# A change to a kernel

A Trainium2 kernel in raw Bass. Each change is traced through the code before it is run; then its result is given, and at the end why.

## The inputs

From the reference program:

~~~python
D_MODEL = 1024
BATCH = 1
SEQ = 512
DEPTH = 1
CHUNK = 64
GMLP_BLOCK = 128
GMLP_GROUPS = 4
GMLP_WIDTH = D_MODEL
GMLP_GROUP_DIM = GMLP_WIDTH // GMLP_GROUPS
SB_HEADS = 16
SB_HEAD_DIM = 64
SB_WIDTH = SB_HEADS * SB_HEAD_DIM
SB_QBLOCK = 128
D_FF = 2816
N_BRANCHES = 2
D_IN = 2 * GMLP_WIDTH + 3 * SB_WIDTH + N_BRANCHES * D_MODEL
EPS = 1e-6
HEAD_DIM = 64
N_SWA_HEADS = 8
N_SWA_KV = 2
WINDOW = 128
BLOCK = 128
N_DSA_HEADS = 4
N_IDX_HEADS = 4
IDX_DIM = 64
TOPK_MAX = 256
N_MEM_HEADS = 4
MEM_LEN = 256
N_BRANCH = 3
D_FF_2 = 4 * D_MODEL
ROPE_THETA = 10000.0
SWA_WIDTH = N_SWA_HEADS * HEAD_DIM
SWA_KV_WIDTH = N_SWA_KV * HEAD_DIM
DSA_WIDTH = N_DSA_HEADS * HEAD_DIM
MEM_WIDTH = N_MEM_HEADS * HEAD_DIM
IN_SPLITS = (SWA_WIDTH, SWA_KV_WIDTH, SWA_KV_WIDTH,
             DSA_WIDTH, HEAD_DIM, HEAD_DIM,
             N_IDX_HEADS * IDX_DIM, IDX_DIM, N_IDX_HEADS,
             MEM_WIDTH, N_BRANCH * D_MODEL)
D_IN_2 = sum(IN_SPLITS)
_drawn_inputs = setup_inputs
def setup_inputs(seed=0):
    out = dict(first_inputs(seed))
    for name, value in second_inputs(seed + 1).items():
        if name != "x":
            out[name + "_2"] = value
    return out
def setup_inputs(seed=0):
    import zlib
    import numpy as np
    out = dict(_drawn_inputs(seed))
    spreads = {}
    factors = {'b_gate': 4.069,
     'gmlp_ln_g': 3.45,
     'gmlp_ln_b': 3.111,
     'g_mix_2': 4.772,
     'b_gate_2': 28.043,
     'sinks_2': 64.0,
     'g_mem_2': 8.0,
     'g_mlp_2': 8.763,
     'g_final_2': 8.246}
    for name, (base, spread) in spreads.items():
        noise = np.random.default_rng([zlib.crc32(name.encode()), seed]).standard_normal(out[name].shape)
        drawn = base * np.exp(spread * noise) if base else spread * noise
        out[name] = __import__('jax').numpy.asarray(drawn.astype(out[name].dtype))
    for name, factor in factors.items():
        out[name] = (out[name] * factor).astype(out[name].dtype)
    return out
~~~

## The kernel

This version passes the check below. Parts that the changes do not touch are left out, as marked.

~~~python
from contextlib import ExitStack
import concourse.bass as bass
from concourse import mybir
from concourse.alu_op_type import AluOpType as ALU
ACT = mybir.ActivationFunctionType
AX = mybir.AxisListType
F32 = mybir.dt.float32
FR = mybir.dt.float32r
I32 = mybir.dt.int32
P = 128
BANK = 512
HD = 64
EPS = 1e-6
SCALE = HD ** -0.5
MASKED = -1e30
OUT_OF_REACH = -1e37
TAKEN = -3e38
ROUND = 1.5 * 2.0 ** 23
TWO_PI = (6.28125, 1.9350051879882812e-03, 3.0199159819567e-07)
PI = 3.1415925
CREDIT = ("pv_done", "wT_copied", "o_copied")
class Tally:
    def __init__(self):
        self.steps, self.i, self.per = dict.fromkeys(CREDIT, 1), None, {}
    def now(self, key, add=0):
        per = self.per.get(key, 0)
        return self.i * per + (self.steps.get(key, 0) + add) if per else self.steps.get(key, 0) + add
    def next(self, key, by=1):
        assert self.i is None or key in self.per, key
        self.steps[key] = self.steps.get(key, 0) + by
        return self.now(key)
    def unit(self):
        u = self.next("unit") - 1
        c, per = self.steps["unit"] - 1, self.per.get("unit", 0)
        assert per % 2 == 0
        landed = self.i * (16 * per) + 32 * (c // 2 + 1) if per else 32 * (c // 2 + 1)
        return u, c % 2, landed
    def loop(self, eng, turns, **per):
        return _Loop(self, eng, turns, per)
class _Loop:
    def __init__(self, tally, eng, turns, per):
        self.t, self.turns, self.per = tally, turns, per
        self.ctx = eng.Fori(0, turns)
    def __enter__(self):
        self.t.i, self.t.per = self.ctx.__enter__(), self.per
        self.before = dict(self.t.steps)
        return self.t.i
    def __exit__(self, *a):
        t = self.t
        if a[0] is None:
            made = {k: n - self.before.get(k, 0) for k, n in t.steps.items()}
            assert {k: n for k, n in made.items() if n} == self.per, (made, self.per)
            for k, n in self.per.items():
                t.steps[k] = self.before.get(k, 0) + n * self.turns
        t.i, t.per = None, {}
        return self.ctx.__exit__(*a)
def build(nc, A, out):
    D, S = A["x"].shape[2], A["x"].shape[1]
    KT, TT = D // P, S // P
    M_LEN = A["mem_2"].shape[1]
    PCOLS = 1732
    V_S, K_D, V_D, Q_I, K_I, W_I, Q_M = 640, 1024, 1088, 1152, 1408, 1472, 1476
    KDUP = PCOLS
    TILE_COLS = [0, 128, 256, 384, 768, 896, Q_I, Q_I + 128, Q_M, Q_M + 128] + [KDUP + P * j for j in range(4)]
    QS, QD, QI, QM, KS, KD, KI = 0, 4, 6, 8, 10, 12, 13
    ROWS = [("ff1_norm", 8), ("mix_norm", 8), ("ff2_norm", 8), ("g_mix_2", 8), ("g_mem_2", 8),
            ("g_mlp_2", 8), ("b_gate", 16), ("b_gate_2", 24)]
    COL = {name: sum(r for _, r in ROWS[:j]) for j, (name, _) in enumerate(ROWS)}
    NCOLS = sum(r for _, r in ROWS)
    HALVES_FF2, HALVES_MLP = 70, 138
    OB = [P * b * (b + 1) // 2 for b in range(TT)]
    ctx = ExitStack()
    with ctx:
        def sb(name, shape, dt=F32):
            return ctx.enter_context(nc.sbuf_tensor(name, shape, dt))
        def sem(name):
            return ctx.enter_context(nc.semaphore(name))
# ... lines 78 to 88 left out
        before = wsT[:, 0, :]
# ... lines 90 to 93 left out
        SS, VAR, REC, ROOT, NEW, R = (stat[:, 4 * j:4 * j + 4] for j in range(6))
# ... lines 95 to 99 left out
        def layout(gap, *tensors):
            with ExitStack() as c:
                if gap:
                    c.enter_context(nc.sbuf_tensor("gap_" + tensors[0][0], [P, gap], F32))
                return [c.enter_context(nc.sbuf_tensor(n, s, d)) for n, s, d in tensors]
# ... lines 105 to 125 left out
        o_hi, o_lo = layout(4 * T16, ("o_hi", [P, 8, S], FR), ("o_lo", [P, 8, S], FR))
        gates2, merged2 = layout(0, ("gates2", [P, 24, S], F32), ("merged2", [P, KT, S], F32))
        m2_hi, m2_lo = layout(0, ("m2_hi", [P, KT, S], FR), ("m2_lo", [P, KT, S], FR))
        flat = tmp[:, :, :, :].rearrange("p a b c -> p (a b c)")
        ang, turns, r_sin, r_cos, sin_t, cos_t, misc = (trig[:, j, :] for j in range(7))
        freq, pos_f = misc[:, 0:32], misc[:, 32:36]
        ps = ctx.enter_context(nc.psum_tensor("ps", [P, 8, BANK], F32))
# ... lines 133 to 139 left out
        half_ready = sem("half_ready")
        half_freed = sem("half_freed")
        prod_ready = sem("prod_ready")
        acthi_ready = sem("acthi_ready")
        operand_ready = sem("operand_ready")
        made = sem("made")
        masks_made = sem("masks_made")
        cols_tr = sem("cols_tr")
        cols_ready = sem("cols_ready")
        sq_ready = sem("sq_ready")
        var_ready = sem("var_ready")
        root_ready = sem("root_ready")
        xn_ready = sem("xn_ready")
        xn_used = sem("xn_used")
        out_ready = sem("out_ready")
        dve_step = sem("dve_step")
        vg_copied = sem("vg_copied")
        ln_ready = sem("ln_ready")
        mix_ready = sem("mix_ready")
        mix_copied = sem("mix_copied")
        pair_ready = sem("pair_ready")
        z_ready = sem("z_ready")
        sig_ready = sem("sig_ready")
        masked_ready = sem("masked_ready")
        w_ready = sem("w_ready")
        wT_ready = sem("wT_ready")
        wT_copied = sem("wT_copied")
        pv_done = sem("pv_done")
        o_copied = sem("o_copied")
        trig_ready = sem("trig_ready")
        sin_ready = sem("sin_ready")
        rope_ready = sem("rope_ready")
        tr_ready = sem("tr_ready")
        tr_copied = sem("tr_copied")
        z_freed = sem("z_freed")
        iscore_ready = sem("iscore_ready")
        causal_ready = sem("causal_ready")
        logit_ready = sem("logit_ready")
        exp_ready = sem("exp_ready")
        prob_ready = sem("prob_ready")
        pT_ready = sem("pT_ready")
        pT_copied = sem("pT_copied")
        o_ready = sem("o_ready")
        stored = sem("stored")
        def kpn(name):
            return A[name][0].rearrange("(k p) n -> p k n", p=P)
        JOBS = []
        for b in range(TT):
            if b:
                JOBS += [("index", b, c, P * (b + 1)) for c in range(2)]
            JOBS += [("window", b, c, P * min(b + 1, 2)) for c in range(2)]
            JOBS += [("chosen", b, c, P * (b + 1)) for c in range(2)] + [("memory", b, 0, M_LEN)]
        SLABS = [(4 * c if kind == "index" else 1) for kind, _, c, _ in JOBS]
        DONE = [sum(SLABS[:j]) for j in range(len(JOBS) + 1)]
        GROUPS_BETWEEN = DONE[-1] // 8
        assert DONE[-1] == 32
        def heads_of(kind, c):
            if kind in ("chosen", "index"):
                return [(2 * c + e, BANK * e) for e in range(2)]
            return [(4 * c + g, BANK * (g % 2) + 256 * (g // 2)) for g in range(4)]
        block = ctx.enter_context(nc.Block())
        @block.sync
        def _(sp):
            n = Tally()
            def unit(parts):
                u, slot, _ = n.unit()
                if n.i is not None or u >= 2:
                    sp.wait_ge(lo_ready, u - 1)
                for dst, src in parts(raw[:, slot]):
                    sp.dma_start(dst, src).then_inc(raw_ready[slot], 16)
            def slabs(w, k0, m, c0, width=BANK):
                a = (m + 1) // 2
                unit(lambda r: [(r[:, 0:a, 0:width], w[:, k0:k0 + a, bass.ds(c0, width)]),
                                (r[:, a:m, 0:width], w[:, k0 + a:k0 + m, bass.ds(c0, width)])])
            def gate_up(name, c0):
                gate, up = kpn(name + "_w_gate"), kpn(name + "_w_up")
                for k0 in (0, 4):
                    unit(lambda r: [(r[:, :, 0:256], gate[:, k0:k0 + 4, bass.ds(c0, 256)]),
                                    (r[:, :, 256:512], up[:, k0:k0 + 4, bass.ds(c0, 256)])])
            def groups(name, turns, c0, width=BANK, k0=0, kt=KT):
                w = kpn(name)
                with n.loop(sp, turns, unit=kt // 4) as i:
                    for k in range(k0, k0 + kt, 4):
                        slabs(w, k, 4, i * width + c0, width)
            def ffn(name, first):
                down = kpn(name + "_w_down")
                if first:
                    gate_up(name, 0)
                with n.loop(sp, 8 - first, unit=2) as i:
                    gate_up(name, i * 256 + 256 * first)
                groups(name + "_w_down", 2, 0, kt=16)
                with n.loop(sp, 3, unit=2) as i:
                    gate_up(name, i * 256 + 2048)
                with n.loop(sp, 2, unit=2) as i:
                    for k0 in (16, 19):
                        slabs(down, k0, 3, i * BANK)
            for t in range(TT):
                sp.dma_start(x[:, t, :], A["x"][0, t * P:(t + 1) * P, :]).then_inc(x_in, 16)
            ffn("ff1", 1)
            groups("w_in", 2, 1024)
            groups("w_in", 4, 2048)
            groups("w_in", 2, 4096)
            groups("w_in", 2, 0)
            groups("w_in", 2, 5120)
            groups("w_branch_a", 2, 0)
            groups("w_in", 2, 6144)
            groups("w_branch_b", 2, 0)
            groups("w_out", 2, 0)
# ... lines 248 to 266 left out
        def _(pool):
# ... lines 268 to 276 left out
            for e in range(2):
                for c in range(2):
                    pool.dma_start(snk[:, 4 * c + 2 * e:4 * c + 2 * e + 2],
                                   A["sinks_2"][0].rearrange("(c a e) -> e c a", c=2, e=2)[e, c].partition_broadcast(P),
                                   allow_slow_non_contiguous=True).then_inc(const_in, 16)
            pool.dma_start(pos_i[:], A["positions_2"][0].rearrange("(t p) -> p t", p=P),
                           allow_slow_non_contiguous=True).then_inc(const_in, 16)
            pool.memset(ident[:], 0.0).then_inc(made, 1)
            pool.memset(ones_row[:], 1.0).then_inc(made, 1)
# ... lines 286 to 334 left out
        def _(pe):
            n = Tally()
            def three(out_, w, a, weights_first, first, last):
                (wh, wl), (ah, al) = w, a
                for j, (p, q) in enumerate(((wh, ah), (wh, al), (wl, ah))):
                    lhs, rhs = (p, q) if weights_first else (q, p)
                    mm = pe.matmul(out_, lhs, rhs, start=first and j == 0, stop=last and j == 2)
                return mm
            def group(act, units, weights_first, width=BANK, first_group=False, operands=()):
                k, kt = 0, sum(units)
                for j, m in enumerate(units):
                    u, slot, _ = n.unit()
                    pe.wait_ge(lo_ready, u + 1)
                    if operands:
                        pe.wait_ge(operand_ready, operands[j])
                    for s in range(m):
                        for b in range(4):
                            if k == 0 and b in (0, 2) and not first_group:
                                pe.wait_ge(half_freed, n.now("half_freed", -1 if b == 0 else 0))
                            wc = slice(b * P, (b + 1) * P) if weights_first else slice(0, width)
                            ac = slice(0, S) if weights_first else slice(b * P, (b + 1) * P)
                            mm = three(ps[:, b, 0:S if weights_first else width],
                                       (w_hi[:, slot, s, wc], w_lo[:, slot, s, wc]),
                                       (act[0][:, k, ac], act[1][:, k, ac]), weights_first, k == 0, k == kt - 1)
                            if k == kt - 1 and b in (1, 3):
                                mm.then_inc(half_ready, 1)
                        k += 1
                    if j < len(units) - 1:
                        mm.then_inc(weights_used, 1)
                n.next("half_freed", 2)
            def groups(turns, act, units, weights_first, width=BANK, new=()):
                operands = fresh(*new)
                with n.loop(pe, turns, unit=len(units), half_freed=2):
                    group(act, units, weights_first, width, operands=operands)
            def fresh(*new):
                before = n.now("operand_ready")
                if new:
                    n.next("operand_ready", new[-1])
                return [before + k for k in new]
            def norm_transposes(tiles):
                for t in range(tiles):
                    pe.wait_ge(xn_ready, n.next("xn_ready"))
                    for k in range(KT):
                        tr = pe.transpose(ps[:, k, t * P:(t + 1) * P],
                                          tmp[:, t % 2, k // 4, (k % 4) * P:(k % 4 + 1) * P], ident[:])
                    tr.then_inc(xn_used, 1)
            h = (h_hi, h_lo)
            hid = (hid_hi, hid_lo)
            def ffn(first):
                norm_transposes(TT)
                if first:
                    group(h, (4, 4), True, first_group=True, operands=fresh(4, 8))
                    groups(7, h, (4, 4), True)
                else:
                    groups(8, h, (4, 4), True, new=(4, 8))
                groups(2, hid, (4, 4, 4, 4), False, new=(2, 4, 6, 8))
                groups(3, h, (4, 4), True)
                groups(2, hid, (3, 3), False, new=(2, 3))
            pe.wait_ge(made, 3)
# ... lines 394 to 398 left out
            pe.wait_ge(cols_ready, 2)
            ffn(True)
            norm_transposes(TT)
            groups(2, h, (4, 4), False, new=(4, 8))
            groups(4, h, (4, 4), True)
            groups(2, h, (4, 4), False)
            pe.wait_ge(ln_ready, TT)
            for j in range(KT):
                if j >= 4:
                    pe.wait_ge(mix_copied, j - 3)
                for t in range(TT):
                    o = ps[:, 4 + j % 4, t * P:(t + 1) * P]
                    pe.matmul(o, vg[:, j, t, :], wsT[:, j // 2, :], start=True, stop=False)
                    mm = pe.matmul(o, ones_row[0:1, :], bs_row[0:1, (j // 2) * P:(j // 2 + 1) * P],
                                   start=False, stop=True)
                mm.then_inc(mix_ready, 1)
            groups(2, h, (4, 4), True)
            groups(2, h, (4, 4), True)
            groups(2, (ya_hi, ya_lo), (4, 4), True, new=(2, 4))
            pe.wait_ge(half_freed, n.now("half_freed"))
            with n.loop(pe, KT, pair_ready=3, sig_ready=8, w_ready=8, wT_copied=2, o_copied=1):
                pe.wait_ge(pair_ready, n.next("pair_ready", 3))
                for hh in range(2):
                    half = slice(HD * hh, HD * hh + HD)
                    for b in range(TT):
                        if hh:
                            pe.wait_ge(sig_ready, n.next("sig_ready"))
                        pe.matmul(ps[:, 4 + b, 0:P * (b + 1)], pair[half, 0, b * P:(b + 1) * P],
                                  pair[half, 1, 0:P * (b + 1)], start=True, stop=True).then_inc(z_ready, 1)
                n.next("sig_ready", 4)
                for hh in range(2):
# ... lines 430 to 440 left out
                    for s, at in enumerate((0, 512, 896, 1152)):
                        mm = pe.matmul(ps[HD * hh:HD * hh + HD, 3, s * P:S],
                                       pair[:, 2, s * P + HD * hh:s * P + HD * hh + HD],
                                       wT[:, at:at + S - s * P], start=s == 0, stop=s == TT - 1,
                                       skip_group_check=True)
                    mm.then_inc(pv_done, 1)
                n.next("o_copied")
            pe.wait_ge(o_copied, n.now("o_copied"))
            groups(2, h, (4, 4), True)
            groups(2, h, (4, 4), True, new=(1, 2))
            groups(2, (m_hi, m_lo), (4, 4), False, new=(2, 4))
            ffn(False)
            norm_transposes(M_LEN // P)
            operands = fresh(4, 8)
            for j in range(2):
# ... lines 456 to 458 left out
                for s in range(4):
                    k = 4 * j + s
                    for b in range(4):
                        if k == 0 and b in (0, 2):
                            pe.wait_ge(half_freed, n.now("half_freed", -1 if b == 0 else 0))
                        keys = b < 2
                        wc = slice(b * P, (b + 1) * P) if keys else slice(256, 512)
                        ac = slice(0, M_LEN) if keys else slice((b - 2) * P, (b - 1) * P)
                        mm = three(ps[:, b, 0:256], (w_hi[:, slot, s, wc], w_lo[:, slot, s, wc]),
                                   (h_hi[:, k, ac], h_lo[:, k, ac]), keys, k == 0, k == KT - 1)
                        if k == KT - 1 and b in (1, 3):
                            mm.then_inc(half_ready, 1)
                if j == 0:
# ... lines 472 to 485 left out
            def scores(j):
                kind, b, c, nk = JOBS[j]
                if j:
                    pe.wait_ge(z_freed, j)
                for g, at in heads_of(kind, c):
                    half = slice(HD * (g % 2), HD * (g % 2) + HD)
                    q0 = {"window": QS, "chosen": QD, "index": QI, "memory": QM}[kind] + g // 2
                    if kind == "window":
                        k = qkT[half, KS + c, (b + 1) * P - nk:(b + 1) * P]
                    elif kind == "memory":
                        k = memT[half, g // 2, :]
                    else:
                        k = qkT[half, KI if kind == "index" else KD, 0:nk]
                    mm = pe.matmul(ps[:, 4 + at // BANK, at % BANK:at % BANK + nk],
                                   qkT[half, q0, b * P:(b + 1) * P], k, start=True, stop=True)
                mm.then_inc(z_ready, 1)
            def transposes(j):
                kind, b, c, nk = JOBS[j]
                pe.wait_ge(prob_ready, n.next("prob_ready"))
                pe.wait_ge(o_copied, n.now("o_copied"))
                heads = heads_of(kind, c)
                for g, at in heads:
                    for kb in range(nk // P):
                        to = kb * len(heads) * P + (g % len(heads)) * P
                        tr = pe.transpose(ps[:, 6 + to // BANK, to % BANK:to % BANK + P],
                                          logits[:, at + kb * P:at + (kb + 1) * P], ident[:])
                tr.then_inc(pT_ready, 1)
            def values(j):
                kind, b, c, nk = JOBS[j]
                pe.wait_ge(pT_copied, n.next("pT_copied"))
                for g in range(4 if kind == "memory" else 1):
                    for kb in range(nk // P):
                        if kind == "window":
                            v = vals[:, b + 1 - nk // P + kb, HD * c:HD * c + HD]
                            w = slice(kb * BANK, (kb + 1) * BANK)
                        elif kind == "chosen":
                            v, w = vals[:, kb, 2 * HD:3 * HD], slice(kb * 256, (kb + 1) * 256)
                        else:
                            v = memv[:, kb, HD * g:HD * g + HD]
                            w = slice(kb * BANK + g * P, kb * BANK + (g + 1) * P)
                        mm = pe.matmul(ps[0:HD, 6, g * P:g * P + w.stop - w.start], v, pT[:, w],
                                       start=kb == 0, stop=kb == nk // P - 1)
                mm.then_inc(o_ready, 1)
                n.next("o_copied")
            def slab(at):
                nonlocal slot
                k = at % KT
                if k % 4 == 0:
                    u, slot, _ = n.unit()
                    pe.wait_ge(lo_ready, u + 1)
                for b in range(4):
                    if k == 0 and b in (0, 2):
                        pe.wait_ge(half_freed, n.now("half_freed", -1 if b == 0 else 0))
                    mm = three(ps[:, b, :], (w_hi[:, slot, k % 4, b * P:(b + 1) * P], w_lo[:, slot, k % 4, b * P:(b + 1) * P]),
                               (h_hi[:, k, :], h_lo[:, k, :]), True, k == 0, k == KT - 1)
                    if k == KT - 1 and b in (1, 3):
                        mm.then_inc(half_ready, 1)
                if k == 3:
                    mm.then_inc(weights_used, 1)
                if k == KT - 1:
                    n.next("half_freed", 2)
            slot = 0
            scores(0)
            for j, job in enumerate(JOBS):
                if j + 1 < len(JOBS):
                    scores(j + 1)
                for at in range(DONE[j], DONE[j + 1]):
                    slab(at)
                if job[0] != "index":
                    transposes(j)
                    values(j)
            groups(6 - GROUPS_BETWEEN, h, (4, 4), True)
            swa, rest = fresh(1, 2)
            for _ in range(2):
                group((o_hi[:, 0:4, :], o_lo[:, 0:4, :]), (4,), True, operands=[swa])
                group((o_hi[:, 4:6, :], o_lo[:, 4:6, :]), (2,), True, operands=[rest])
                group((o_hi[:, 6:8, :], o_lo[:, 6:8, :]), (2,), True)
            groups(2, (m2_hi, m2_lo), (4, 4), False, new=(2, 4))
            norm_transposes(TT)
            for c in range(2):
                groups(4, h, (4, 4), True, new=() if c else (4, 8))
                groups(2, hid, (4, 4, 4, 4), False, new=(2, 4, 6, 8))
        @block.scalar
        def _(act):
            n = Tally()
            def split(units):
                for j in range(units):
                    _, slot, landed = n.unit()
                    if j:
                        act.wait_ge(weights_used, n.next("weights_used"))
                    elif n.i is not None or n.now("half_ready"):
                        act.wait_ge(half_ready, n.now("half_ready"))
                    act.wait_ge(raw_ready[slot], landed)
                    act.activation(w_hi[:, slot], raw[:, slot], ACT.Copy).then_inc(hi_ready, 1)
            def complete():
                act.wait_ge(half_ready, n.next("half_ready"))
            def passed(halves=2):
                n.next("half_ready", halves)
                n.next("half_freed", halves)
            def dve_groups(turns, units):
                with n.loop(act, turns, unit=units, weights_used=units - 1, half_ready=2, half_freed=2):
                    split(units)
                    passed()
            def copy_groups(turns, dst):
                with n.loop(act, turns, unit=2, weights_used=1, half_ready=2, half_freed=2) as i:
                    split(2)
                    for hf in range(2):
                        complete()
                        to = dst(i, hf)
                        act.activation(to, ps[:, 2 * hf:2 * hf + 2, 0:to.shape[2]], ACT.Copy).then_inc(half_freed, 1)
                        n.next("half_freed")
            def high(dst, src):
                act.wait_ge(prod_ready, n.next("prod_ready"))
                act.activation(dst, src, ACT.Copy).then_inc(acthi_ready, 1)
            def root():
                act.wait_ge(var_ready, n.next("var_ready"))
                act.activation(ROOT, REC, ACT.Sqrt).then_inc(root_ready, 1)
            def squares(src):
                act.activation(stat[:, 96:97], ident[:, 0:1], ACT.Sqrt)
                if n.now("half_freed"):
                    act.wait_ge(half_freed, n.now("half_freed", -1))
                for t in range(2):
                    act.activation(ps[:, 4 + 2 * t:6 + 2 * t, :],
                                   src[:, t, :].rearrange("p (a b) -> p a b", a=2), ACT.Square,
                                   accum_out=SS[:, t:t + 1]).then_inc(sq_ready, 1)
                root()
            def norm(src, tiles, gain):
                squares(src)
                act.wait_ge(xn_used, n.next("xn_used", tiles))
                for k in range(KT):
                    act.activation(h_hi[:, k, 0:tiles * P], ps[:, k, 0:tiles * P], ACT.Copy,
                                   scale=cols[:, gain + k:gain + k + 1]).then_inc(acthi_ready, 1)
            def gate_groups(turns, dst, bias, tile0=0):
                with n.loop(act, turns, unit=2, weights_used=1, half_ready=2, half_freed=2) as i:
                    split(2)
                    for b in range(4):
                        if b % 2 == 0:
                            complete()
                        a = act.activation(dst[:, bass.ds(i * 4 + (b + tile0), 1), :], ps[:, b:b + 1, :], ACT.Sigmoid,
                                           bias=cols[:, bass.ds(i * 4 + (b + bias), 1)])
                        if b % 2:
                            a.then_inc(half_freed, 1)
                            n.next("half_freed")
            def gate_up(i, tile0):
                split(2)
                complete()
                act.activation(tmp[:, 0], ps[:, 0:2, :], ACT.Silu).then_inc(half_freed, 1)
                n.next("half_ready")
                act.wait_ge(half_freed, n.next("half_freed", 2))
                act.activation(hid_hi[:, bass.ds(i * 2 + tile0, 2), :], tmp[:, 1], ACT.Copy).then_inc(acthi_ready, 1)
            def gates_up(turns, tile0):
                with n.loop(act, turns, unit=2, weights_used=1, half_ready=2, half_freed=2) as i:
                    gate_up(i, tile0)
            def ffn(gain, first=0):
                norm(x, TT, gain)
                if first:
                    gate_up(0, 0)
                gates_up(8 - first, 2 * first)
                dve_groups(2, 4)
                gates_up(3, 0)
                dve_groups(2, 2)
# ... lines 647 to 649 left out
            act.wait_ge(cols_ready, 2)
            ffn(COL["ff1_norm"], 1)
            norm(x, TT, COL["mix_norm"])
            with n.loop(act, 2, unit=2, weights_used=1, half_ready=2, half_freed=2) as i:
                split(2)
# ... lines 655 to 682 left out
            act.wait_ge(operand_ready, 8 + 11 + 8 + 4)
            gate_groups(2, merged, COL["b_gate"])
            dve_groups(2, 2)
            with n.loop(act, KT, z_ready=8, wT_ready=2, pv_done=2):
# ... lines 687 to 693 left out
                for hh in range(2):
# ... lines 695 to 698 left out
                    act.activation(wT[:, 512:1280].rearrange("p (a b) -> p a b", a=2), ps[:, 1:3, 0:384],
                                   ACT.Copy).then_inc(wT_copied, 1)
            gate_groups(2, gate_b, COL["b_gate"] + 8)
            act.wait_ge(o_copied, 1 + KT)
            for j in range(2):
# ... lines 704 to 709 left out
            dve_groups(2, 2)
            ffn(COL["ff2_norm"])
            squares(x)
            act.wait_ge(rows_in, 48)
            act.wait_ge(out_ready, TT)
            norm(mem_tok, M_LEN // P, COL["g_mem_2"])
            split(2)
            complete()
# ... lines 718 to 720 left out
            n.next("half_freed", 2)
            norm(x, TT, COL["g_mix_2"])
            copy_groups(2, lambda i, hf: proj[:, 2 * hf:2 * hf + 2, bass.ds(i * BANK, BANK)])
            copy_groups(2, lambda i, hf: proj[:, 2 * hf:2 * hf + 2, bass.ds(i * 354 + 1024, 354)])
# ... lines 725 to 727 left out
            for j in range(len(TILE_COLS)):
                act.wait_ge(tr_ready, j + 1)
                act.activation(qkT[:, j, :], ps[:, j % 8, :], ACT.Copy).then_inc(tr_copied, 1)
            between = [0, 0]
            def stream(done):
                while between[0] < 2 * GROUPS_BETWEEN and 4 * between[0] <= done:
                    if between[0] and between[0] % 2 == 0:
                        gates_out(between[1])
                        between[1] += 1
                    between[0] += 1
                    _, slot, landed = n.unit()
                    if between[0] % 2 == 0:
                        act.wait_ge(weights_used, n.next("weights_used"))
                    else:
                        act.wait_ge(half_ready, n.now("half_ready"))
                    act.wait_ge(raw_ready[slot], landed)
                    act.activation(w_hi[:, slot], raw[:, slot], ACT.Copy).then_inc(hi_ready, 1)
            def gates_out(i):
                for b in range(4):
                    if b % 2 == 0:
                        complete()
                    c = COL["b_gate_2"] + 4 * i + b
                    a = act.activation(gates2[:, 4 * i + b, :], ps[:, b, :], ACT.Sigmoid, bias=cols[:, c:c + 1])
                    if b % 2:
                        a.then_inc(half_freed, 1)
                        n.next("half_freed")
            z0 = n.now("z_ready")
            for j, (kind, b, c, nk) in enumerate(JOBS):
                stream(DONE[j])
                if kind == "index":
                    act.wait_ge(z_ready, z0 + j + 1)
                    act.wait_ge(prob_ready, n.now("prob_ready"))
                    act.activation(flat.rearrange("p (h s) -> p h s", h=4)[:, 2 * c:2 * c + 2, 0:nk],
                                   ps[:, 4:6, 0:nk], ACT.Relu).then_inc(z_freed, 1)
                    continue
                heads = heads_of(kind, c)
                act.wait_ge(logit_ready, n.next("logit_ready"))
                for g, (_, at) in enumerate(sorted(heads, key=lambda x: x[1])):
                    e = act.activation(logits[:, at:at + nk], logits[:, at:at + nk], ACT.Exp,
                                       bias=neg[:, g:g + 1], accum_out=tot[:, g:g + 1])
                if kind == "window":
                    e = act.activation(snk_e[:, 0:4], snk_e[:, 0:4], ACT.Exp)
                e.then_inc(exp_ready, 1)
                n.next("prob_ready")
                act.wait_ge(pT_ready, n.next("pT_ready"))
                w = (nk // P) * len(heads) * P
                act.activation(pT[:, 0:w], ps[:, 6:8, :].rearrange("p a b -> p (a b)")[:, 0:w],
                               ACT.Copy).then_inc(pT_copied, 1)
            gates_out(GROUPS_BETWEEN - 1)
            act.wait_ge(o_copied, 1 + KT + 20)
            for j in range(2):
                act.activation(o_hi[:, 4 * j:4 * j + 4, :], oT[:, 4 * j:4 * j + 4, :], ACT.Copy).then_inc(acthi_ready, 1)
            gate_groups(6 - GROUPS_BETWEEN, gates2, COL["b_gate_2"] + 4 * GROUPS_BETWEEN, 4 * GROUPS_BETWEEN)
            for c in range(2):
                for kind in range(3):
                    split(1)
                    for hf in range(2):
                        passed(1)
                        if kind == 2:
                            t = slice(4 * c + 2 * hf, 4 * c + 2 * hf + 2)
                            high(m2_hi[:, t, :], merged2[:, t, :])
            dve_groups(2, 2)
            norm(x, TT, COL["g_mlp_2"])
            for c in range(2):
                with n.loop(act, 4, unit=2, weights_used=1, half_ready=2, half_freed=2, prod_ready=2) as i:
                    split(2)
                    for hf in range(2):
                        complete()
                        act.activation(tmp[:, 0], ps[:, 2 * hf:2 * hf + 2, :], ACT.Relu).then_inc(half_freed, 1)
                        n.next("half_freed")
                        high(hid_hi[:, bass.ds(i * 4 + 2 * hf, 2), :], tmp[:, 1])
                if c == 0:
                    dve_groups(2, 4)
                else:
                    split(4)
                    passed()
                    split(3)
                    passed()
            squares(x)
        @block.vector
        def _(dve):
            n = Tally()
            def step(ins):
                ins.then_inc(dve_step, 1)
                dve.wait_ge(dve_step, n.next("dve_step"))
            def split(units):
                for _ in range(units):
                    _, slot, _ = n.unit()
                    dve.wait_ge(hi_ready, n.next("hi_ready"))
                    dve.tensor_tensor(w_lo[:, slot], raw[:, slot], w_hi[:, slot].bitcast(F32),
                                      ALU.subtract).then_inc(lo_ready, 1)
            def complete():
                dve.wait_ge(half_ready, n.next("half_ready"))
            def freed(ins):
                ins.then_inc(half_freed, 1)
                n.next("half_freed")
            def low(dst, src, hi):
                dve.wait_ge(acthi_ready, n.next("acthi_ready"))
                dve.tensor_tensor(dst, src, hi.bitcast(F32), ALU.subtract).then_inc(operand_ready, 1)
                n.next("operand_ready")
            def act_groups(turns):
                with n.loop(dve, turns, unit=2, hi_ready=2, half_ready=2, half_freed=2):
                    split(2)
                    n.next("half_ready", 2)
                    n.next("half_freed", 2)
            def rsqrt(w, src, scale):
                V, C, Q, N_, O = (a[:, 0:w] for a in (VAR, REC, ROOT, NEW, R))
                step(dve.tensor_scalar(V, src, scale, EPS, ALU.mult, ALU.add))
                dve.reciprocal(C, V).then_inc(var_ready, 1)
                dve.wait_ge(root_ready, n.next("root_ready"))
                step(dve.tensor_tensor(N_, Q, Q, ALU.mult))
                step(dve.tensor_tensor(N_, N_, V, ALU.mult))
                step(dve.tensor_scalar(N_, N_, -0.5, 1.5, ALU.mult, ALU.add))
                step(dve.tensor_tensor(O, Q, N_, ALU.mult))
            def squares(src, tiles):
                if tiles > 2 and n.now("half_freed"):
                    dve.wait_ge(half_freed, n.now("half_freed"))
                for t in range(2, tiles):
                    ins = dve.tensor_tensor_reduce(ps[:, 2 * t - 4:2 * t - 2, :].rearrange("p a b -> p (a b)"),
                                                   src[:, t, :], src[:, t, :], 1.0, 0.0, ALU.mult, ALU.add,
                                                   SS[:, t:t + 1])
                if tiles > 2:
                    step(ins)
                dve.wait_ge(sq_ready, n.next("sq_ready", 2))
                rsqrt(4, SS, 1.0 / D)
# ... lines 853 to 867 left out
            def last_norm(rows_at):
                squares(x, TT)
                dve.wait_ge(rows_in, rows_at)
                for t in range(TT):
                    dve.scalar_tensor_tensor(out=x[:, t, :], in0=x[:, t, :], scalar=R[:, t:t + 1], in1=rows[:],
                                             op0=ALU.mult, op1=ALU.mult).then_inc(out_ready, 1)
            def gate_up(turns):
                with n.loop(dve, turns, unit=2, hi_ready=2, half_ready=2, half_freed=2, acthi_ready=1, operand_ready=1) as i:
                    split(2)
                    dve.wait_ge(half_freed, n.next("half_freed"))
                    n.next("half_ready")
                    complete()
                    freed(dve.tensor_tensor(tmp[:, 1], tmp[:, 0], ps[:, 2:4, :], ALU.mult))
                    low(hid_lo[:, bass.ds(i * 2, 2), :], tmp[:, 1], hid_hi[:, bass.ds(i * 2, 2), :])
            def residual(turns, units, scale):
                with n.loop(dve, turns, unit=units, hi_ready=units, half_ready=2, half_freed=2) as i:
                    split(units)
                    add(i, scale)
            def add(i, scale):
                for hf in range(2):
                    complete()
                    to = x[:, 2 * hf:2 * hf + 2, bass.ds(i * BANK, BANK)]
                    freed(dve.scalar_tensor_tensor(out=to, in0=ps[:, 2 * hf:2 * hf + 2, :], scalar=scale, in1=to,
                                                   op0=ALU.mult, op1=ALU.add))
            def ffn(gain):
                norm(x, TT, gain)
                gate_up(8)
                residual(2, 4, 0.5)
                gate_up(3)
                residual(2, 2, 0.5)
# ... lines 898 to 904 left out
            dve.wait_ge(x_in, 16 * TT)
            ffn(COL["ff1_norm"])
            norm(x, TT, COL["mix_norm"])
            act_groups(2)
            with n.loop(dve, 4, unit=2, hi_ready=2, half_ready=2, half_freed=2, dve_step=9, root_ready=1) as i:
                split(1)
# ... lines 911 to 930 left out
                n.next("half_freed", 2)
            act_groups(2)
            with n.loop(dve, 2, unit=2, hi_ready=2, half_ready=2, half_freed=2, acthi_ready=2, operand_ready=2) as i:
                split(2)
                for hf in range(2):
# ... lines 936 to 941 left out
                    low(ya_lo[:, t, :], tmp[:, 1], ya_hi[:, t, :])
            act_groups(2)
            with n.loop(dve, 2, unit=2, hi_ready=2, half_ready=2, half_freed=2) as i:
                split(2)
# ... lines 946 to 954 left out
            with n.loop(dve, KT, masked_ready=16, dve_step=8, pv_done=2) as i:
# ... lines 956 to 964 left out
                dve.tensor_copy(qT[:, bass.ds(i, 1), :], ps[:, 3:4, :]).then_inc(o_copied, 1)
            act_groups(2)
            for j in range(2):
                t = slice(4 * j, 4 * j + 4)
# ... lines 969 to 979 left out
            residual(2, 2, 1.0)
            ffn(COL["ff2_norm"])
            last_norm(48)
            norm(mem_tok, M_LEN // P, COL["g_mem_2"])
            split(2)
            n.next("half_ready", 2)
            n.next("half_freed", 2)
            norm(x, TT, COL["g_mix_2"])
            step(dve.tensor_copy(pos_f, pos_i[:]))
            for t in range(TT):
# ... lines 990 to 999 left out
            dve.tensor_scalar(r_cos, r_cos, PI, -PI, ALU.min, ALU.max).then_inc(trig_ready, 1)
            act_groups(4)
            dve.wait_ge(sin_ready, 1)
            dve.wait_ge(half_freed, n.now("half_freed"))
# ... lines 1004 to 1023 left out
            def outputs(j):
                kind, b, c, nk = JOBS[j]
                dve.wait_ge(o_ready, n.next("o_ready"))
                tiles = 1 if kind == "chosen" else 2
                t0 = {"window": 2 * c, "chosen": 4 + c, "memory": 6}[kind]
                src = ps[0:HD, 6, 0:2 * P * tiles].rearrange("p (a e t) -> p a e t", a=tiles, e=2)
                for e in range(2):
                    ins = dve.tensor_copy(oT[HD * e:HD * e + HD, t0:t0 + tiles, b * P:(b + 1) * P], src[:, :, e, :])
                ins.then_inc(o_copied, 1)
            between = [0, 0]
            def stream(done):
                while between[0] < 2 * GROUPS_BETWEEN and 4 * between[0] <= done:
                    between[0] += 1
                    split(1)
            before = None
            for j, (kind, b, c, nk) in enumerate(JOBS):
                stream(DONE[j])
                if kind == "index":
                    if c == 0:
                        continue
# ... lines 1044 to 1049 left out
                        if g < 3:
                            step(ins)
                    ins.then_inc(iscore_ready, 1)
                    if before is not None:
                        outputs(before)
                        before = None
                    dve.wait_ge(causal_ready, b + 1)
                    for r in range(P // 8):
                        step(dve.max(mx, sc))
                        step(dve.match_replace(sc, mx, sc, TAKEN))
                    step(dve.tensor_scalar(sc, sc, 10 * OUT_OF_REACH, MASKED, ALU.is_gt, ALU.mult))
                    continue
                heads, row = (2, BANK) if kind == "chosen" else (4, 256)
                lg = logits[:].rearrange("p (h s) -> p h s", s=row)[:, :, 0:nk]
                z = ps[:, 4:6, :].rearrange("p a (c s) -> p (a c) s", s=row)[:, :, 0:nk]
                dve.wait_ge(z_ready, z0 + j + 1)
                dve.wait_ge(pT_ready, n.now("pT_ready"))
                n.next("pT_ready")
                if kind == "memory":
                    ins = dve.tensor_scalar(lg, z, SCALE, None, ALU.mult)
                else:
                    if kind == "chosen" and b == 0:
                        dve.wait_ge(causal_ready, 1)
                    if kind == "window":
                        dve.wait_ge(masks_made, 3)
                    mask = swa_mask[:, 256 - nk:256] if kind == "window" else flat[:, 0:nk]
                    ins = dve.scalar_tensor_tensor(out=lg, in0=z, scalar=SCALE,
                                                   in1=mask.unsqueeze(1).broadcast_to([P, heads, nk]),
                                                   op0=ALU.mult, op1=ALU.add)
                ins.then_inc(z_freed, 1)
                dve.wait_ge(z_freed, j + 1)
                step(dve.tensor_reduce(mx[:, 0:heads], lg, AX.X, ALU.max))
                if kind == "window":
                    sink = snk[:, 4 * c:4 * c + 4]
                    step(dve.tensor_tensor(mx[:, 0:4], mx[:, 0:4], sink, ALU.max))
                    dve.tensor_tensor(snk_e[:, 0:4], sink, mx[:, 0:4], ALU.subtract)
                dve.tensor_scalar(neg[:, 0:heads], mx[:, 0:heads], -1.0, None, ALU.mult).then_inc(logit_ready, 1)
                if before is not None:
                    outputs(before)
                before = j
                dve.wait_ge(exp_ready, n.next("exp_ready"))
                if kind == "window":
                    step(dve.tensor_tensor(tot[:, 0:4], tot[:, 0:4], snk_e[:, 0:4], ALU.add))
                step(dve.reciprocal(rec[:, 0:heads], tot[:, 0:heads]))
                dve.tensor_tensor(lg, lg, rec[:, 0:heads].unsqueeze(2).broadcast_to([P, heads, nk]),
                                  ALU.mult).then_inc(prob_ready, 1)
            outputs(before)
            n.next("half_ready", 2 * GROUPS_BETWEEN)
            n.next("half_freed", 2 * GROUPS_BETWEEN)
            for j in range(2):
                t = slice(4 * j, 4 * j + 4)
                low(o_lo[:, t, :], oT[:, t, :], o_hi[:, t, :])
            act_groups(6 - GROUPS_BETWEEN)
            for c in range(2):
                for kind in range(3):
                    split(1)
                    for hf in range(2):
                        complete()
                        t = slice(4 * c + 2 * hf, 4 * c + 2 * hf + 2)
                        g = slice(8 * kind + 4 * c + 2 * hf, 8 * kind + 4 * c + 2 * hf + 2)
                        banks = ps[:, 2 * hf:2 * hf + 2, :]
                        if kind == 0:
                            freed(dve.tensor_tensor(merged2[:, t, :], gates2[:, g, :], banks, ALU.mult))
                            continue
                        dve.tensor_tensor(tmp[:, 0], gates2[:, g, :], banks, ALU.mult).then_inc(half_freed, 1)
                        dve.wait_ge(half_freed, n.next("half_freed"))
                        ins = dve.tensor_tensor(merged2[:, t, :], merged2[:, t, :], tmp[:, 0], ALU.add)
                        if kind == 1:
                            step(ins)
                        else:
                            ins.then_inc(prod_ready, 1)
                            low(m2_lo[:, t, :], merged2[:, t, :], m2_hi[:, t, :])
            residual(2, 2, 1.0)
            norm(x, TT, COL["g_mlp_2"])
            for c in range(2):
                with n.loop(dve, 4, unit=2, hi_ready=2, half_ready=2, half_freed=2, acthi_ready=2, operand_ready=2) as i:
                    split(2)
                    for hf in range(2):
                        t = bass.ds(i * 4 + 2 * hf, 2)
                        n.next("half_ready")
                        dve.wait_ge(half_freed, n.next("half_freed"))
                        dve.wait_ge(operand_ready, n.now("operand_ready"))
                        dve.tensor_tensor(tmp[:, 1], tmp[:, 0], tmp[:, 0], ALU.mult).then_inc(prod_ready, 1)
                        low(hid_lo[:, t, :], tmp[:, 1], hid_hi[:, t, :])
                if c == 0:
                    residual(2, 4, 1.0)
                else:
                    for i in range(2):
                        split(4 - i)
                        add(i, 1.0)
            last_norm(64)
_INS = ["x", "ff1_norm", "ff1_w_gate", "ff1_w_up", "ff1_w_down", "mix_norm", "w_in", "b_gate",
        "gmlp_ln_g", "gmlp_ln_b", "gmlp_w_s", "gmlp_b_s", "w_branch_a", "w_branch_b", "w_out",
        "ff2_norm", "ff2_w_gate", "ff2_w_up", "ff2_w_down", "final_norm", "mem_2", "positions_2",
        "g_mix_2", "w_in_2", "b_gate_2", "sinks_2", "g_mem_2", "w_mem_kv_2", "w_proj_swa_2",
        "w_proj_dsa_2", "w_proj_mem_2", "w_out_2", "g_mlp_2", "w_mlp_in_2", "w_mlp_out_2", "g_final_2"]
def kernel(**inputs):
    import numpy as np
    import concourse.bacc as bacc
    from concourse.bass_utils import run_bass_kernel_spmd
    nc = bacc.Bacc("TRN2", target_bir_lowering=False, num_devices=1)
    arrays, aps = {}, {}
    def give(name, a):
        arrays[f"in_{name}"] = a
        aps[name] = nc.dram_tensor(f"in_{name}", a.shape, mybir.dt.from_np(a.dtype), kind="ExternalInput").ap()
# ... lines 1155 to 1159 left out
    out = nc.dram_tensor("out_0", shape, F32, kind="ExternalOutput").ap()
# ... lines 1161 to 1164 left out
~~~

## The check

Each version is built for the chip and then run in the instruction-level simulator with its race detector on. The run must end, and the outputs must be finite and agree with the reference within bounds. A version can fail by a data race, a semaphore race, a deadlock, NaN or inf, wrong values, a read of memory that it has not written, or a refusal by the build. The simulator fills memory that was never written with NaN and refuses most reads of bytes that still belong to an earlier tile. The race detector takes semaphore waits and drains, with what follows from them, as order. Queue order serves between TensorE's matmuls and transposes, except in the row-tile case below; on another engine it does not order a compute instruction's write after an earlier compute instruction's read, whatever the distance. It also counts as data races, when nothing orders them, two engines on one PSUM bank and 32-partition quadrant, reads included; two matmuls from different row tiles of one tiling mode into one bank and quadrant; and two Pool instructions in which different Q7 cores both read or both write the same 16 partitions, the cores being counted from each operand's start partition. A wait on an engine's compute instruction covers its earlier compute instructions. Most reads of SBUF or PSUM bytes last written under another tensor's name are refused, padding included.

## Change 1, to the kernel above

~~~diff
--- before.py
+++ after.py
@@ -189,10 +189,10 @@
                 JOBS += [("index", b, c, P * (b + 1)) for c in range(2)]
             JOBS += [("window", b, c, P * min(b + 1, 2)) for c in range(2)]
             JOBS += [("chosen", b, c, P * (b + 1)) for c in range(2)] + [("memory", b, 0, M_LEN)]
-        SLABS = [(4 * c if kind == "index" else 1) for kind, _, c, _ in JOBS]
+        SLABS = [2, 2, 2, 2, 1] + [0, 4, 2, 1, 2, 2, 1] + [0, 3, 2, 2, 2, 2, 1] + [0, 4, 2, 1, 3, 3, 2]
         DONE = [sum(SLABS[:j]) for j in range(len(JOBS) + 1)]
-        GROUPS_BETWEEN = DONE[-1] // 8
-        assert DONE[-1] == 32
+        GROUPS_BETWEEN = 6
+        assert DONE[-1] == 8 * GROUPS_BETWEEN and all(8 * g in DONE for g in range(GROUPS_BETWEEN))
         def heads_of(kind, c):
             if kind in ("chosen", "index"):
                 return [(2 * c + e, BANK * e) for e in range(2)]
@@ -554,7 +554,6 @@
                 if job[0] != "index":
                     transposes(j)
                     values(j)
-            groups(6 - GROUPS_BETWEEN, h, (4, 4), True)
             swa, rest = fresh(1, 2)
             for _ in range(2):
                 group((o_hi[:, 0:4, :], o_lo[:, 0:4, :]), (4,), True, operands=[swa])
@@ -777,7 +776,6 @@
             act.wait_ge(o_copied, 1 + KT + 20)
             for j in range(2):
                 act.activation(o_hi[:, 4 * j:4 * j + 4, :], oT[:, 4 * j:4 * j + 4, :], ACT.Copy).then_inc(acthi_ready, 1)
-            gate_groups(6 - GROUPS_BETWEEN, gates2, COL["b_gate_2"] + 4 * GROUPS_BETWEEN, 4 * GROUPS_BETWEEN)
             for c in range(2):
                 for kind in range(3):
                     split(1)
@@ -1099,7 +1097,6 @@
             for j in range(2):
                 t = slice(4 * j, 4 * j + 4)
                 low(o_lo[:, t, :], oT[:, t, :], o_hi[:, t, :])
-            act_groups(6 - GROUPS_BETWEEN)
             for c in range(2):
                 for kind in range(3):
                     split(1)
~~~

### Trace

1. The hunks, in order.
 - Hunk 1: `SLABS` becomes a hand-written list of 26 counts. `GROUPS_BETWEEN` goes from 4 to 6, with a new assert. This touches `DONE`, the three `stream`/`slab` schedules, banks 0-3, `w_hi`/`w_lo` slots, `gates2` tiles 16-23, and `half_ready`, `half_freed`, `weights_used`, `hi_ready` and `lo_ready`.
 - Hunk 2: PE drops `groups(6 - GROUPS_BETWEEN, h, (4, 4), True)`.
 - Hunk 3: ACT drops the matching `gate_groups`.
 - Hunk 4: DVE drops `act_groups(6 - GROUPS_BETWEEN)`.

2. Build-time counts. `JOBS` holds 5 entries for b=0 and 7 each for b=1..3, so 26, and the list has 5+7+7+7 = 26. The sums are 9, 12, 12 and 15, total 48 = 8*6. `DONE[0..26]` = 0,2,4,6,8,9,9,13,15,16,18,20,21,21,24,26,28,30,32,33,33,37,39,40,43,46,48. The values 0, 8, 16, 24, 32 and 40 are all present, so the assert holds.

3. Removed groups. Two groups of two units leave PE, ACT and DVE together. Twelve units are now streamed instead of eight. PE adds `n.next("half_freed", 2)` per eight slabs, six times. ACT runs `gates_out` for 0..4 inside `stream` and 5 at `gates_out(GROUPS_BETWEEN - 1)`. DVE adds 12 to both half tallies. The totals agree with the former 8 units plus 2*2, so the SP side, whose lines are left out here, can keep the same weight order.

4. First trips. At job 0, `stream(0)` prepares unit 0, and PE runs slabs 0 and 1. Job 1 runs slabs 2 and 3, the latter signalling `weights_used`. Job 2 has `DONE[2]=4`, so unit 1 is prepared before its slab. At job 4, `stream(8)` calls `gates_out(0)`, waiting for the halves of slab 7. PE issues that slab in job 3, before `transposes(3)`. Unit 2 then follows its `half_ready` wait, so reuse of slot 0 is ordered.

5. Does each unit become ready before PE needs it? PE executes `pe.wait_ge(lo_ready, u + 1)` at slabs divisible by 4. ACT and DVE prepare unit v only when `4 * between[0] <= done`, with done = `DONE[j]`. Units whose first slab equals some `DONE[j]` are prepared at that job's start: 4, 8, 16, 20, 24, 28, 32 and 40 qualify. The rest are 12, 36 and 44.

6. Slab 12 falls in job 6, an index job (c=1, slabs 9-12). There ACT waits for `z_ready` and an already due `prob_ready`, does the Relu and executes `continue`. At job 7, `stream(13)` prepares unit 3, needing only `weights_used` from slab 11. DVE finishes its top-k, whose `outputs(before)` needs the already issued `values(4)`, and then splits unit 3. PE is released. Slab 36 in job 20 (33-36) is the same shape and closes by that same `continue`.

7. Slab 44: jobs 19-25 are index, index, window, window, chosen, chosen, memory. Job 24 is chosen c=1 and owns slabs 43, 44 and 45. At its start ACT and DVE call `stream(43)`. Units through 10 (slab 40) are done, and for unit 11 the test is 44 <= 43, false. Neither engine prepares unit 11 in this job.

8. PE in job 24 issues `scores(25)`. Its `z_freed` wait of 25 is met by DVE's job 24 increment. PE then runs slab 43 and reaches slab 44, where k = 4 and `k % 4 == 0`. It waits for `lo_ready` of unit 11. `transposes(24)` comes after this loop in PE's program.

9. ACT in job 24 does the Exp, signals `exp_ready`, then executes `act.wait_ge(pT_ready, n.next("pT_ready"))`. Only `tr.then_inc(pT_ready, 1)` in `transposes(24)` can supply that count, since each nonindex job adds one. ACT therefore never reaches `stream(DONE[25]) = stream(46)`, where unit 11's `hi_ready` would be produced.

10. Can DVE break the cycle? It signals `prob_ready` for job 24, enters job 25, and in `split(1)` waits for `hi_ready` of unit 11, owed by ACT. It cannot produce `lo_ready`. Could an earlier surplus of `lo_ready` satisfy PE? Each `split` makes exactly one per unit and PE asks for `u + 1`, so no. The cycle PE -> DVE -> ACT -> PE is closed.

11. Remaining places. `gates2` tiles 16-19 are now written at job 23, during attention. What occupies those bytes depends on the layout calls left out, so no finding is drawn. Banks 0-3 stay separate from scores in 4-5 and transposes in 6-7. `half_freed` still guards slab 40 against `gates_out(4)`.

12. Weighing: the stop at slab 44 occurs on every schedule, because the assert checks only multiples of 8 while units turn over every 4 slabs. An alias under the later gate tiles is only possible, on unseen lines. The forecast is a deadlock in job 24.

Verdict before the run: it deadlocks (chance of passing: 3 in 100).

### Result

The version passed the check.

## Why change 1 passed

A near version deadlocked:

~~~text
DeadlockException: Deadlock detected!
simulate(): machine quiescent with 36 timeline(s) still parked — deadlock:
  core 0 I-1211: parked on SemWait { wait: SyncWait { sync_type: semaphore, id: 143, ant_name: Some("iscore_ready"), wait_mode: sem_ge_imm, wait_value: Some(2), wait_reg: None }, receive_overhead_ns: 8 }
  core 0 I-4529: parked on SemWait { wait: SyncWait { sync_type: semaphore, id: 109, ant_name: Some("half_freed"), wait_mode: sem_ge_imm, wait_value: Some(113), wait_reg: None }, receive_overhead_ns: 29 }
[cut]
~~~

From that version to this one:

~~~diff
--- before.py
+++ after.py
@@ -190,8 +190,8 @@
             JOBS += [("window", b, c, P * min(b + 1, 2)) for c in range(2)]
             JOBS += [("chosen", b, c, P * (b + 1)) for c in range(2)] + [("memory", b, 0, M_LEN)]
-        SLABS = [{"index": 4 * c, "window": 2, "chosen": 2, "memory": 1}[kind] for kind, _, c, _ in JOBS]
+        SLABS = [2, 2, 2, 2, 1] + [0, 4, 2, 1, 2, 2, 1] + [0, 3, 2, 2, 2, 2, 1] + [0, 4, 2, 1, 3, 3, 2]
         DONE = [sum(SLABS[:j]) for j in range(len(JOBS) + 1)]
         GROUPS_BETWEEN = 6
-        assert DONE[-1] == 8 * 6
+        assert DONE[-1] == 8 * GROUPS_BETWEEN and all(8 * g in DONE for g in range(GROUPS_BETWEEN))
         def heads_of(kind, c):
             if kind in ("chosen", "index"):
~~~

The deciding rule comes from the code. ACT and DVE work one unit ahead of PE. ACT's `split` fills a group's first unit after `half_ready` and the next after `weights_used`, and the last group ends with `split(3)` where PE uses four units. So stream index v prepares PE unit v+1: unit 11, which slab 44 needs, is index 10, prepared at `stream(40)` in job 23. No job owns more than four slabs, so no job outruns that lead, and only the banks can close a cycle.

Slab 8g waits on `half_freed` for `gates_out(g - 1)`, which ACT runs only inside a `stream(done)` with done ≥ 8g. The new assert, `all(8 * g in DONE for g in range(GROUPS_BETWEEN))`, starts each such slab at a job boundary. Slab 16 opens job 9, where `stream(16)` runs `gates_out(1)` first.

In the near version `DONE[8]` = 15 and `DONE[9]` = 17, so slab 16 lies inside job 8. `stream(15)` does not run `gates_out(1)`, and ACT then waits for `pT_ready`, while PE waits before `transposes(8)`. The printed groups give 110 halves before slab 0, so slab 16's b = 0 wait is 113, matching `half_freed ... Some(113)`. That wait follows `lo_ready` in `slab`, so unit 4 was ready. The `iscore_ready` wait at 2 is likely downstream.

On a chip. No chip run of this version is shown, and a pass in the simulator leaves that open.

The trace in hindsight. The forecast was wrong. Steps 4 and 5 assumed that stream index v is PE unit v, and step 7 carried this into "for unit 11 the test is 44 <= 43, false". The test for PE unit 11 is 40 <= 40, in job 23. Steps 8 to 10 built the cycle on it. Step 10's "Each `split` makes exactly one per unit" gives a rate and says nothing about a lead.

The printed code shows the lead: ACT and DVE end on 4 + 3 units against PE's two groups of `(4, 4, 4, 4)`. Also, `split` waits for `weights_used` before its second unit; with two slots and no lead, that would hold back a free slot. Step 6's slab 12 therefore had its unit from `stream(8)`, not `stream(13)`.

Step 12 faulted the assert for testing only multiples of 8. Those are exactly the slabs that need a bank freed. Step 2 had found each 8g in `DONE`, and step 11 touched slab 40 and `gates_out(4)`, but no step joined the two to see that this is what clears the bank waits. Its question about the bytes of `gates2` did not fail in this run.

To carry over. When work is interleaved by a hand-written schedule, establish how far the producer runs ahead by matching its totals and slot-reuse waits against the consumer's. Then test separately, at each job boundary, the operand waits and the bank-free waits.
